# A change to a kernel

A Trainium2 kernel in raw Bass. Each change is traced through the code before it is run; then its result is given, and at the end why.

## The inputs

From the reference program:

~~~python
D_MODEL = 2048
BATCH = 1
SEQ = 256
DEPTH = 1
DEC_BATCH = 8
DEC_SEQ = 8
PAST_LEN = 2048
PAGE_SIZE = 128
N_META = 16
MIX_WIDTH = D_MODEL
GLA_WIDTH = MIX_WIDTH // 2
GLA_HEADS = 4
GLA_DV = GLA_WIDTH // GLA_HEADS
GLA_DK = GLA_DV // 2
GLA_KEY_WIDTH = GLA_HEADS * GLA_DK
GLA_RANK = 16
GLA_GATE_NORM = 16.0
GLA_CHUNK = 64
S5_WIDTH = MIX_WIDTH - GLA_WIDTH
S5_GROUP = 16
S5_GROUPS = S5_WIDTH // S5_GROUP
S5_STATE = 64
N_GROUPS = 4
EXPERTS_PER_GROUP = 8
N_EXPERTS = N_GROUPS * EXPERTS_PER_GROUP
EXPERT_HIDDEN = D_MODEL // 4
TOP_K = 2
EXPERT_BLOCK = 128
EPS = 1e-6
IN_COLS = 2 * GLA_KEY_WIDTH + 2 * GLA_WIDTH + GLA_RANK + S5_WIDTH
kernel_name = 'hymba_gla_s5_hmoe_step'
~~~

The reference program's inputs, by name, type and shape:

~~~text
x_prompt: float32 [1, 256, 2048]
x_sample: float32 [8, 8, 2048]
state_gla: float32 [1, 8, 4, 128, 256]
state_s5_re: float32 [1, 8, 64, 64]
state_s5_im: float32 [1, 8, 64, 64]
meta: float32 [16, 2048]
g_mix: float32 [1, 2048]
w_in: float32 [1, 2048, 4112]
w_gk2: float32 [1, 16, 512]
b_gk: float32 [1, 512]
g_gla: float32 [1, 4, 256]
lam_re: float32 [1, 64, 64]
lam_im: float32 [1, 64, 64]
log_dt: float32 [1, 64]
s5_b_re: float32 [1, 64, 64, 16]
s5_b_im: float32 [1, 64, 64, 16]
s5_c_re: float32 [1, 64, 16, 64]
s5_c_im: float32 [1, 64, 16, 64]
d_skip: float32 [1, 64, 16]
w_glu: float32 [1, 1024, 1024]
b_glu: float32 [1, 1024]
w_out: float32 [1, 2048, 2048]
g_ffn: float32 [1, 2048]
w_rg: float32 [1, 2048, 4]
b_rg: float32 [1, 4]
w_re: float32 [1, 4, 2048, 8]
b_re: float32 [1, 4, 8]
w_gate: float32 [1, 32, 2048, 512]
w_up: float32 [1, 32, 2048, 512]
w_down: float32 [1, 32, 512, 2048]
g_final: float32 [2048]
~~~

## The kernel

This version passes the check below. Parts that the changes do not touch are left out, as marked.

~~~python
import math
from contextlib import ExitStack
import concourse.bass as bass
from concourse import mybir
F32 = mybir.dt.float32
I32 = mybir.dt.int32
U32 = mybir.dt.uint32
BF16 = mybir.dt.bfloat16
ALU = mybir.AluOpType
ACT = mybir.ActivationFunctionType
AX = mybir.AxisListType
D = 2048
KT = D // 128
N_META, SEQ, NSEQ, DSEQ = 16, 256, 8, 8
# ... lines 15 to 20 left out
H, DK, DV = 4, 128, 256
# ... lines 22 to 24 left out
LC = 4
NCK, NPC, NCO, MC = T // LC, NPRE // LC, TO // LC, N_META // LC
# ... lines 27 to 32 left out
SPC = CL // DSEQ
NG, EPG, NE, HID = 4, 8, 32, 512
CAP = 32
EPR = 4
SLOTS = EPR * CAP
NA = 2 * TO
NOVF = (NA - 1) // (CAP + 1)
NROUND = NE // EPR
GPAD = 8
NL = GPAD + NE
NOP = (NOVF + EPR - 1) // EPR
# ... lines 44 to 50 left out
NO_ROW = 4096
# ... lines 52 to 77 left out
class Region:
    def __init__(self, arena, start, size):
        self.arena, self.at, self.end = arena, start, start + size
    def take(self, *shape, parts=128):
        n = int(math.prod(shape))
        a = self.arena[0:parts, self.at:self.at + n]
        self.at += n
        assert self.at <= self.end, (self.at, self.end)
        if len(shape) == 1:
            return a
        names = "abcd"[:len(shape)]
        return a.rearrange(f"p ({' '.join(names)}) -> p {' '.join(names)}", **dict(zip(names[1:], shape[1:])))
# ... lines 90 to 94 left out
def build(nc, A):
    ctx = ExitStack()
    with ctx:
        def sem(name):
            return ctx.enter_context(nc.semaphore(name))
        arena = ctx.enter_context(nc.sbuf_tensor("arena", [128, ARENA], F32))
        ps = ctx.enter_context(nc.psum_tensor("ps", [128, 8, 512], F32))
        SIZE_A, SIZE_B, SIZE_C, SIZE_D = 24576, 8192, 5120, 12288
        at_b = SIZE_A
        at_c = at_b + SIZE_B
        at_d = at_c + SIZE_C
# ... lines 106 to 130 left out
        xr = arena[0:XT_ROWS, at_v:at_v + 3 * D].rearrange("p (t d) -> p t d", t=3)
# ... lines 132 to 146 left out
        Psel = r.take(3, SLOTS)
        slot = r.take(SLOTS)
        destf = r.take(3, 2)
        tokf, toki = r.take(3), r.take(3).bitcast(I32)
        rowid = r.take(1).bitcast(I32)
        fold, slotL = r.take(128), r.take(128)
        Psel2 = Region(arena, r.at, 384).take(3, SLOTS)
        hsel, gfinX = r.take(512), r.take(512)
        xrow0 = Region(arena, at_c + D, D).take(D)
        yq = Region(arena, at_c + D, 512).take(512)
# ... lines 157 to 159 left out
        fold2, x4h = r.take(2, CAP), r.take(EPR)
        r = Region(arena, at_b + D, SIZE_B - D)
        xT = r.take(KT, SLOTS)
        GUs = r.take(HID)
        Hs = r.take(4, CAP)
        HT = r.take(4, CAP)
        xrow = r.take(D)
        rt = Region(arena, at_b + SIZE_B - 1024, 1024)
        mixT = Region(arena, at_c, SIZE_C).take(16, TO)
        r = Region(arena, at_c, SIZE_C)
# ... lines 170 to 176 stand in the diff
        b_ld = r.take(2, NJ * GC)
        prm = r.take(21, NJ)
        r = Region(arena, at_c + 8 * TO, 8 * TO)
        Bt = r.take(2, NJ, 4)
        At = r.take(2, NJ, 17)
        Gm = [r.take(4, 128) for _ in range(2)]
        K0 = r.take(4, 32)
        pad4 = b_ld.rearrange("p r (q i x) -> p r q i x", q=4, i=LC)
        r = Region(arena, at_c + 8 * TO, 512)
# ... lines 186 to 195 left out
        S = r.take(H, DV)
# ... lines 197 to 212 left out
        hrow = Region(arena, at_d, 6144).take(3, D)
        hn = Region(arena, at_d + 6144, 6144).take(3, D)
# ... lines 215 to 225 left out
        r.take(4)
        at_x2 = r.at
        Hp = [r.take(2, 4, NCK + 1) for _ in range(2)]
        dec = [r.take(4, NCK) for _ in range(2)]
        KT_ = r.take(128)
        r = Region(arena, at_x2, 2688)
        Kexp = r.take(SPC, 128)
        Vn = [r.take(DV) for _ in range(2)]
# ... lines 234 to 239 stand in the diff
        br, ssp, hss = r.take(NL), r.take(3, 8), r.take(8)
        hT = [Region(arena, at_d + 6144 + 2 * D + 2 * TO * b, 2 * TO).take(2, TO) for b in range(2)]
        r = rt
        ewt = r.take(3, 2)
        slotp = r.take(1)
        slotpi = r.take(1).bitcast(I32)
        ovexp = r.take(EPR * NOP).bitcast(I32)
        novf = r.take(1).bitcast(I32)
        ssum = r.take(16)
        tri, ones = r.take(128), r.take(128)
        iota32 = r.take(NE)
        iota32i = r.take(NE).bitcast(I32)
        sloti = r.take(SLOTS).bitcast(I32)
        r = Region(arena, at_b + D + KT * SLOTS, 2048)
        Lg = r.take(3, NL)
        gmx, gix, gidx = r.take(3, 8), r.take(3, 8).bitcast(U32), r.take(3, 1)
        off, lem, egrp = r.take(3, NE), r.take(3, NE), r.take(NE)
        v8, ix8, eid = r.take(3, 8), r.take(3, 8).bitcast(U32), r.take(3, 2)
        M, Mx = r.take(3, 2, NE), r.take(3, 2, NE)
        M01 = r.take(3 * NE // 2).bitcast(BF16).rearrange("p (t e) -> p t e", t=3)
# ... lines 260 to 263 left out
        cnt, ov, ovc, t32 = r.take(NE), r.take(NE), r.take(NE), [r.take(NE), r.take(NE)]
        novb = r.take(NE)
        logT = Region(arena, at_b + D, 2 * TO).take(2, TO, parts=NL)
        ovcmp = r.take(EPR * NOP, NE)
        ovf = r.take(EPR * NOP)
# ... lines 269 to 353 left out
        piece_loaded = [sem(f"piece_loaded{i}") for i in range(12)]
        weights_used = sem("weights_used")
        p_step, p_half = sem("p_step"), sem("p_half")
        p_ready = sem("p_ready")
        x_turned = sem("x_turned")
        hn_stored = sem("hn_stored")
        xrow_cleared = sem("xrow_cleared")
        rows_named, row_known, rows_loaded = sem("rows_named"), sem("row_known"), sem("rows_loaded")
        xT_a, xT_b = sem("xT_a"), sem("xT_b")
# ... lines 363 to 366 left out
        out_a, out_b = sem("out_a"), sem("out_b")
        diag_ready = sem("diag_ready")
        spread_done = sem("spread_done")
# ... lines 370 to 373 left out
        gains_loaded = sem("gains_loaded")
        spread_copied = sem("spread_copied")
        small_done = sem("small_done")
# ... lines 377 to 408 left out
        hn_rows = nc.dram_tensor("hn_rows", (TO, D), F32, kind="Internal").ap()
# ... lines 410 to 415 left out
        def _(sp):
# ... lines 417 to 420 left out
            def load_chunk(n):
                kind, i = CHUNKS[n]
                if n >= 2:
                    k0, i0 = CHUNKS[n - 2]
                    if k0 == "out":
                        sp.wait_ge(wout_done, 3 * (i0 + 1))
                    else:
                        sp.wait_ge(proj_done, TIDX[(k0, 2 * i0 + 1)] + 1)
                if kind == "glu":
                    src, dst = w_glu[:, :, 256 * i:256 * i + 256], ring[n % 2][:, 0:2048]
                elif kind == "out":
# ... lines 432 to 435 left out
                if n == 0:
                    for g in range(4):
                        sp.dma_start(dst.rearrange("p (k n) -> p k n", n=256)[:, 4 * g:4 * g + 4], src[:, 4 * g:4 * g + 4])\
                            .then_inc(first_loaded[g] if g < 3 else ring_loaded[0], 16)
                    return
                sp.dma_start(dst.rearrange("p (k n) -> p k n", n=256), src).then_inc(ring_loaded[n % 2], 16)
            def load_rows(dst, src, t):
                for b in range(2):
                    d_, s_ = (v.rearrange("r (a b w) -> r a b w", b=2, w=XW)[:, :, b] for v in (dst, src))
                    sp.dma_start(d_, s_).then_inc(x_loaded[t], 16)
# ... lines 446 to 452 left out
            sp.dma_start(vec_ld[0:8], A["g_gla"][0].rearrange("h (m p) -> (h m) p", p=128)).then_inc(vec_loaded, 16)
            sp.dma_start(d_ld, bc(A["d_skip"][0].rearrange("(j g) x -> j (g x)", g=2).unsqueeze(1), 1, LC))\
                .then_inc(vec_loaded, 16)
            sp.dma_start(vec_ld[8:12], A["b_gk"][0].rearrange("(h p) -> h p", p=128)).then_inc(vec_loaded, 16)
            sp.dma_start(vec_ld[20:36], A["g_ffn"][0].rearrange("(k p) -> k p", p=128)).then_inc(vec_loaded, 16)
            sp.dma_start(vec_ld[12:20], A["b_glu"][0].rearrange("(c p) -> c p", p=128)).then_inc(vec_loaded, 16)
            for r_, name in enumerate(("state_s5_re", "state_s5_im")):
                src = A[name][0].rearrange("b (j g) p -> (b j) (g p)", g=2)
                for m in range(2):
                    sp.dma_start(st_ld[:, 2 * r_ + m, :], src[128 * m:128 * m + 128, :]).then_inc(c_loaded, 16)
            for r_, name in enumerate(("s5_c_re", "s5_c_im")):
                src = A[name][0].rearrange("(c g) x p -> (g x) c p", g=8)
                sp.dma_start(c_ld[:, r_], src).then_inc(c_loaded, 16)
            load_chunk(1)
            for r_, name in enumerate(("s5_b_re", "s5_b_im")):
                src = A[name][0].rearrange("(j g) p c -> (g p) j c", g=2)
                sp.dma_start(b_ld[:, r_, :].rearrange("p (j c) -> p j c", c=GC), src).then_inc(s5_loaded, 16)
            sp.wait_ge(masks_made, 1)
            for x in range(4):
                sp.dma_start(wgk[32 * x:32 * x + RANK], A["w_gk2"][0]).then_inc(small_loaded, 16)
            sp.dma_start(wa[:, :, 0:RANK], w_in[:, :, OFF_A:OFF_A + RANK]).then_inc(small_loaded, 16)
            for n in range(2, CIDX[("out", 2)]):
                load_chunk(n)
                if n == CIDX[("r", 3)]:
                    sp.wait_ge(h_used, NB)
                    for s_ in range(SPC):
                        sp.dma_start(sstate[0][:, s_], A["state_gla"][0, s_].rearrange("h k v -> k h v"))\
                          .then_inc(ss_loaded[0], 16)
                if n == CIDX[("glu", 2)]:
                    sp.wait_ge(proj_done, TIDX[("glu", 0)])
                    for s_ in range(SPC):
                        sp.dma_start(sstate[1][:, s_], A["state_gla"][0, SPC + s_].rearrange("h k v -> k h v"))\
                          .then_inc(ss_loaded[1], 16)
            def expert_weights(e, first, pieces, fine=False):
                step = 1 if fine else 2
                for j in pieces[::step]:
                    if j < 8:
                        name, at = ("w_gate", "w_up")[j // 2 % 2], 2 * (j // 4) + j % 2
                        src, used = A[name][0].rearrange("e (p k) n -> e p (k n)", k=KT), 4 * (j // 4) + 2 * (j % 2) + 2
                    else:
                        src, at, used = A["w_down"][0].rearrange("e (p k) n -> e p (k n)", k=4), j - 8, j + 1
                    if not fine:
                        used += 2 if j < 8 else 1
                    if first is not None:
                        sp.wait_ge(weights_used, 12 * first + (used - 12))
                    sp.dma_start(arena[:, 2048 * j:2048 * (j + step)],
                                 src[bass.ds(e, 1), :, 2048 * at:2048 * (at + step)].rearrange("e p n -> (e p) n"))\
                        .then_inc(piece_loaded[j], 16)
            sp.wait_ge(st_added, 2 * st_count(NCH))
            sp.dma_start(A["new_gla_prompt"][0, 0].rearrange("h k v -> k h v"), S).then_inc(s_stored, 16)
            for i in range(2):
                sp.dma_start(A["new_gla_sample"][0, SPC * i:SPC * i + SPC].rearrange("s h k v -> k s h v"), sstate[i])\
                    .then_inc(states_stored, 16)
            for i in range(2, 8):
                load_chunk(CIDX[("out", i)])
                if i == 2:
                    sp.wait_ge(mix_gla, 2 * (NCH - 1))
# ... lines 510 to 516 stand in the diff
            with sp.Fori(0, NOP) as o:
                with sp.If(n_over > o):
                    for i in range(EPR):
                        e = sp.value_load(ovexp[0:1, bass.ds(EPR * o + i, 1)], min_val=0, max_val=NE - 1)
                        expert_weights(e, EPR * o + (NE - EPR + i), range(12))
                sp.nop()
            for i in range(EPR):
                order = [0, 2, 1, 3, 4, 6, 5, 7, 8, 9, 10, 11] if i == EPR - 1 else range(12)
                expert_weights(NE - EPR + i, EPR * n_over + (NE - EPR + i), order, i == EPR - 1)
            outs = [A["y_prompt"][0, 0:128, :], A["y_prompt"][0, 128:256, :], A["y_sample"].rearrange("b t d -> (b t) d")]
            for t in range(3):
                sp.wait_ge(fin_ready, t + 1)
                sp.dma_start(outs[t], hn[0:TR[t], t, :]).then_inc(y_stored, 16)
            sp.wait_ge(y_scattered, 32)
        @block.gpsimd
        def _(pool):
# ... lines 533 to 611 left out
            for m in (qT, kT):
                st(gp.memset(m[:, 0, :, 0:CL if m is qT else PADT], 0.0))
# ... lines 614 to 680 left out
            for lvl, (tab, w) in enumerate([(None, 0), (Bt, 1), (Bt, 2), (At, 1), (At, 2), (At, 4), (At, 8), (At, 16)]):
# ... lines 682 to 684 left out
                if tab is not None:
# ... lines 686 to 721 left out
            pool.dma_start(gT, A["g_ffn"][0].rearrange("(p k) -> p k", k=KT)).then_inc(gains_loaded, 16)
            pool.dma_start(br[:, 0:NG], A["b_rg"].broadcast_to([128, NG])).then_inc(gains_loaded, 16)
            pool.dma_start(br[:, GPAD:], A["b_re"].rearrange("l g e -> l (g e)").broadcast_to([128, NE])).then_inc(gains_loaded, 16)
# ... lines 725 to 731 left out
            st(gp.iota(sloti, pattern=[[1, SLOTS]], base=0, channel_multiplier=0))
            st(gp.iota(slotpi, pattern=[[0, 1]], base=0, channel_multiplier=1))
            st(gp.iota(toki, pattern=[[-128, 3]], base=NO_ROW, channel_multiplier=-1))
# ... lines 735 to 737 left out
            st(gp.iota(iota32i, pattern=[[1, NE]], base=0, channel_multiplier=0))
# ... lines 739 to 749 left out
            st(gp.tensor_copy(slotL.rearrange("p (x s) -> p x s", x=4), bc(sloti[:, SLOTS - CAP:SLOTS].unsqueeze(1), 1, 4)))
            st(gp.tensor_scalar(slotq, slotp, float(SLOTS * (NROUND - 1)), None, ALU.add))
            st(gp.tensor_tensor(x4h, hmask, iota32[:, 0:EPR], ALU.mult))
            st.sync()
            st(gp.tensor_scalar(slotL, slotL, float(SLOTS * (NROUND - 1)), None, ALU.add))
# ... lines 755 to 760 left out
            pool.sem_inc(rconst, 1)
            for t in range(3):
                pool.wait_ge(hn_ready, t + 1)
                pool.dma_start(hn_rows[128 * t:128 * t + TR[t], :], hn[0:TR[t], t, :]).then_inc(hn_stored, 16)
            pool.wait_ge(logits_done, 1)
            pool.wait_ge(xrow_cleared, 1)
            pool.wait_ge(hn_stored, 48)
            pool.wait_ge(row_known, 1)
# ... lines 769 to 781 stand in the diff
                pool.wait_ge(rows_loaded, 16 * m)
                pool.wait_ge(x_turned, 4 * m)
                pool.indirect_dma_start(out=xrow, out_offset=None, in_=hn_rows,
                                        in_offset=bass.IndirectOffsetOnAxis(ap=rowid, axis=0),
                                        bounds_check=TO - 1, oob_is_err=False).then_inc(rows_loaded, 16)
            pool.wait_ge(rows_ready, 2)
            pool.wait_ge(y_stored, 48)
            pool.wait_ge(yq_final, 1)
            pool.indirect_dma_start(out=A["y_prompt"].rearrange("b t (x d) -> (b t x) d", x=4),
# ... lines 791 to 796 left out
        def _(act):
# ... lines 798 to 809 left out
            sc.activation(prm[:, LR:LDT + 1, :], ps[:, 4, 0:3 * NJ].rearrange("p (a j) -> p a j", a=3), ACT.Copy)\
# ... lines 811 to 814 left out
            def square(t):
# ... lines 816 to 818 left out
                ejunk = arena[0:XT_ROWS, D * (t % 2):D * (t % 2) + D]
# ... lines 820 to 829 left out
            sc.activation(MAG4, pr(X), ACT.Exp, scale=float(LC)).then_inc(trig_ready, 1)
            sc.activation(pr(SI), pr(R_), ACT.Sin).then_inc(trig_ready, 1)
            sc.activation(pr(CO), pr(CARG), ACT.Sin).then_inc(trig_ready, 1)
            def copy_states():
                act.wait_ge(prm_turned, 2)
                sc.activation(dR, ps[:, 4, 5 * NJ:6 * NJ], ACT.Copy).then_inc(vec_ready, 1)
                sc.activation(vecs, ps[:, 4, 3 * NJ:3 * NJ + 20], ACT.Copy).then_inc(vec_ready, 1)
                sc.activation(gT2, ps[:, 4, 3 * NJ + 20:3 * NJ + 36], ACT.Copy).then_inc(vec_ready, 1)
                act.wait_ge(xn_turned, 12)
                sc.activation(h0.rearrange("p r b j -> p (r b j)"), ps[:, 7, :], ACT.Copy).then_inc(h0_ready, 1)
            def copy_c():
                for i in range(4):
                    act.wait_ge(pad_turned, i + 1)
                    out = CT[:, i // 2, 4 * (i % 2):4 * (i % 2) + 4, :].rearrange("p c x -> p (c x)")
                    sc.activation(out, ps[:, CB[i], :], ACT.Copy).then_inc(ct_ready, 1)
            def copy_weights(c):
# ... lines 846 to 848 left out
                for r_ in range(2):
                    sc.activation(BW[c % 2][:, r_].rearrange("p q s -> p (q s)"), ps[:, WB[r_], :], ACT.Copy)\
                      .then_inc(bt_ready, 1)
            def decay(c):
# ... lines 853 to 857 left out
                for q in range(4):
                    j = 4 * c + q
                    sc.activation(dec[c % 2][:, q], s5mask, ACT.Copy, scale=MAG4[:, j:j + 1]).then_inc(dec_ready, 1)
            def keep_last(c):
# ... lines 862 to 864 left out
                for r_ in range(2):
                    st(sc.activation(hl[:, r_, :, 4 * c:4 * c + 4].rearrange("p s q -> p q s"),
                                     hp[:, r_, :, NPC:NCK + 1:DSEQ // LC], ACT.Copy))
                st.sync()
                for r_ in range(2):
                    sc.activation(hp[:, r_, :, NPC:NCK:DSEQ // LC],
                                  h0[:, r_, :, 4 * c:4 * c + 4].rearrange("p s q -> p q s"), ACT.Copy).then_inc(hl_saved, 1)
            def read_y(c):
                act.wait_ge(h_used, c + 1)
                for q in range(4):
                    for i in range(LC):
                        at = zT[32 * q:32 * q + 32, c, i:TO:LC]
                        y = sc.activation(at, ps[32 * i:32 * i + 32, YB[c % 2], NCO * q:NCO * q + NCO], ACT.Copy)
                y.then_inc(y_read, 1)
            def evacuate(p):
# ... lines 880 to 884 left out
                if kind == "u":
                    for q in range(4):
                        for t in range(LC):
                            u = sc.activation(U4[32 * t:32 * t + 32, i, q, :], ps[32 * q:32 * q + 32, p % 2, t:T:LC], ACT.Copy)
                    u.then_inc(proj_read, 1)
                elif kind == "a":
                    act.wait_ge(xn_turned, 12)
                    sc.activation(aT, src, ACT.Copy).then_inc(proj_read, 1)
                elif kind in "qkv":
                    if kind == "v" and i == 0:
                        act.wait_ge(xn_turned, 12)
                    if kind == "q":
                        sc.activation(qT[:, 1:, i, :], src[:, 0:TO].rearrange("p (c i) -> p c i", i=CL), ACT.Copy,
                                      scale=DK ** -0.5).then_inc(proj_read, 1)
# ... lines 899 to 903 left out
                    st(sc.activation(dst[:, 0, h_, PADT:CL], src[:, 0:N_META], ACT.Copy))
                    sc.activation(dst[:, 1:, h_, :], src[:, N_META:].rearrange("p (c i) -> p c i", i=CL), ACT.Copy)\
                      .then_inc(proj_read, 1)
                elif kind == "gk":
# ... lines 908 to 913 left out
                elif kind == "r":
# ... lines 915 to 919 left out
            def gates():
# ... lines 921 to 926 left out
                sc.activation(flat[2], flat[2], ACT.Exp, scale=-1.0).then_inc(gate_abs, 1)
                act.wait_ge(gate_abs, 2)
                sc.activation(flat[2], flat[2], ACT.Ln, bias=1.0).then_inc(gate_abs, 1)
            def gate_factors():
                flat = [x.rearrange("p c h i -> p (c h i)") for x in (bG, eb, en)]
                act.wait_ge(gate_b, 3)
                sc.activation(flat[1], flat[0], ACT.Exp, scale=1.0 / 16).then_inc(gate_exp, 1)
                sc.activation(flat[2], flat[2], ACT.Exp, scale=-1.0 / 16).then_inc(gate_exp, 1)
                act.wait_ge(gate_b, 5)
                sc.activation(flat[0], flat[0], ACT.Exp, scale=1.0 / 16).then_inc(gate_exp, 1)
            def copy_v(c):
# ... lines 938 to 940 left out
                sc.activation(Vn[c % 2], ps[:, 4, 0:DV], ACT.Copy).then_inc(v_copied, 1)
            def read_o(c):
                if c >= 1:
                    act.wait_ge(o_done, c)
                    st(sc.activation(junk, ps[:, 6, 0:DV], ACT.Square, accum_out=gss[:, c - 1:c]))
                    sc.activation(o_all[:, c - 1, :], ps[:, 6, 0:DV], ACT.Copy).then_inc(o_read, 1)
            def scale_o(chunks):
                for c in chunks:
                    sc.activation(o_all[:, c, :], o_all[:, c, :], ACT.Copy, scale=gss[:, 16 + c:17 + c]).then_inc(o_scaled, 1)
# ... lines 950 to 986 left out
            for i in range(2):
                act.wait_ge(hl_turned, i + 1)
                sc.activation(hlT[:, 3 * i:3 * i + 3, :], ps[:, 2 + i, 0:384].rearrange("p (a b) -> p a b", b=128),
                              ACT.Copy).then_inc(hl_copied, 1)
            load_table(ACT.Sqrt)
            for i in range(8):
# ... lines 993 to 998 left out
                for k in range(2):
                    act.wait_ge(hn_turned, 2 * i + k + 1)
                    sc.activation(hT[i % 2][:, k, :], ps[:, 2 + k, 0:TO], ACT.Copy).then_inc(hnT_ready, 1)
            act.wait_ge(logits_done, 1)
            sc.activation(logT[:, 1], ps[64:64 + NL, 7, 0:TO], ACT.Copy).then_inc(logitsT_ready, 1)
# ... lines 1004 to 1006 left out
            def scale_h(t):
                sc.activation(hn[0:TR[t], t, :], hrow[0:TR[t], t, :], ACT.Copy, scale=hss[0:TR[t], 4 + t:5 + t])\
                  .then_inc(hn_ready, 1)
            for t in range(3):
                scale_h(t)
            load_table(ACT.Exp)
            for i in range(2):
                act.wait_ge(ex_in, i + 1)
                x_ = (x4.rearrange("p t g -> p (t g)"), x1.rearrange("p t g -> p (t g)"))[i]
                sc.activation(x_, x_, ACT.Exp).then_inc(ex_out, 1)
# ... lines 1017 to 1022 stand in the diff
                if last:
                    return
                act.wait_ge(weights_used, 12 * (n + 1))
                if not (isinstance(m, int) and m == 0):
                    act.wait_ge(sc_done, 6 * m)
                for x in range(2):
                    sc.activation(Os[CAP * i:CAP * i + CAP, 512 * x:512 * x + 512],
                                  ps[CAP * x:CAP * x + CAP, 6 + i % 2, :], ACT.Copy).then_inc(out_a, 1)
            load_table(ACT.Silu)
# ... lines 1032 to 1035 left out
            with act.Fori(1, NROUND - 2) as m:
# ... lines 1037 to 1040 left out
            for i in range(EPR):
                expert(NROUND - 2, i, None)
            n_over = act.value_load(novf[0:1, 0:1], min_val=0, max_val=NOP)
            with act.Fori(0, NOP) as o:
                with act.If(n_over > o):
                    expert(o + (NROUND - 1), 0, o + (NROUND - 1))
                    for i in range(1, EPR):
# ... lines 1048 to 1064 left out
            sc.activation(hsel, ps[:, 6, :], ACT.Copy).then_inc(hsel_copied, 1)
# ... lines 1066 to 1073 left out
        def _(dve):
            ve = nc.vector
            st = Steps(dve, dve_steps)
            def mean(t):
                v = xss[0:XT_ROWS, t:t + 1]
                dve.wait_ge(xn_sq, t + 1)
                ve.tensor_scalar(v, v, 1.0 / D, EPS, ALU.mult, ALU.add).then_inc(xn_rstd, 1)
# ... lines 1081 to 1220 left out
            def forward(c):
# ... lines 1222 to 1231 left out
                for r_ in range(2):
                    first = P1[:, r_].rearrange("p (q m) -> p q m", q=4)[:, :, NPC:NCK:DSEQ // LC]
                    st(ve.tensor_tensor(first, first, ah0[:, r_, 4 * c:4 * c + 4, :], ALU.add))
# ... lines 1235 to 1383 left out
            ve.memset(xrow0, 0.0).then_inc(xrow_cleared, 1)
# ... lines 1385 to 1389 left out
            ve.tensor_scalar(hss[:, 0:3], hss[:, 0:3], 1.0 / D, EPS, ALU.mult, ALU.add).then_inc(h_rstd, 1)
# ... lines 1391 to 1397 left out
            dve.wait_ge(gains_loaded, 3 * 16)
# ... lines 1399 to 1429 left out
            for k in range(2):
                st(ve.tensor_tensor(M[:, :, k, :], bc(iota32.unsqueeze(1), 1, 3), bc(eid[:, :, k:k + 1], 2, NE), ALU.is_equal))
# ... lines 1432 to 1434 left out
            for t in range(3):
                st(ve.tensor_tensor(Mx[:, t], M[:, t], bc(ps[:, 4, NE * t:NE * t + NE].unsqueeze(1), 1, 2), ALU.mult))
# ... lines 1437 to 1440 left out
            st(ve.scalar_tensor_tensor(out=u2[3], in0=eid, scalar=float(CAP), in1=u2[0], op0=ALU.mult, op1=ALU.add))
            st.sync()
            st(ve.scalar_tensor_tensor(out=u2[4], in0=u2[2], scalar=float(NO_ROW), in1=u2[3], op0=ALU.mult, op1=ALU.add))
# ... lines 1444 to 1450 left out
            st(ve.tensor_copy(cnt, ps[:, 4, 3 * NE:4 * NE]))
# ... lines 1452 to 1466 left out
            dve.wait_ge(rows_named, 1)
            ve.tensor_scalar(rowid, ps[:, 3, 0:1], -1.0, float(NO_ROW), ALU.mult, ALU.add).then_inc(row_known, 1)
            st.sync()
            st(ve.tensor_tensor_scan(ovc, ones[:, 0:NE], ov, 0.0, ALU.mult, ALU.add))
# ... lines 1471 to 1480 left out
            st(ve.tensor_scalar(u2[1], u2[1], float(NE - 1), float(CAP), ALU.add, ALU.mult))
# ... lines 1482 to 1488 left out
            st(ve.tensor_tensor(ovcmp[0:1], bc(ovc[0:1, :].unsqueeze(1), 1, EPR * NOP),
                                bc(iota32[0:1, 0:EPR * NOP].unsqueeze(2), 2, NE), ALU.is_le))
            st(ve.tensor_scalar(novb[0:1], ovc[0:1, NE - 1:NE].broadcast_to([1, NE]), 1.0 / EPR, None, ALU.mult))
# ... lines 1492 to 1495 left out
            st(ve.tensor_scalar(ovf[0:1], ovf[0:1], float(NE - 1), None, ALU.min))
# ... lines 1497 to 1501 left out
            dve.sem_inc(small_done, 1)
            def to_diagonals():
                for t in range(3):
                    for k in range(4):
                        src = (destf, ewt)[k // 2][0:TR[t], t, k % 2:k % 2 + 1]
                        ve.tensor_scalar(diag[0:TR[t], t, k, 0:TR[t]], ident[0:TR[t], 0:TR[t]], src, None, ALU.mult)\
                            .then_inc(diag_ready, 1)
            def spread_copies():
                for i, dst in enumerate((slotB, ewtB)):
                    dve.wait_ge(spread_done, i + 1)
                    ve.tensor_copy(dst, ps[:, 4 + 2 * i:6 + 2 * i, 0:TO]).then_inc(spread_copied, 1)
            def way_back(m, column=slotp):
                if isinstance(m, int) and m == 0:
                    dve.wait_ge(spread_copied, 2)
                elif column is not slotp:
                    dve.wait_ge(wsel_ready, m)
                    dve.wait_ge(sc_done, 6 * m)
                else:
                    dve.wait_ge(whalf, m)
                    ve.tensor_scalar(slotp, slotp, float(SLOTS), None, ALU.add).then_inc(wstep, 1)
                    dve.wait_ge(wstep, m)
                    dve.wait_ge(wsel_ready, m)
                    dve.wait_ge(sc_done, 6 * m)
                ve.scalar_tensor_tensor(out=Wh, in0=slotB, scalar=column, in1=ewtB, op0=ALU.is_equal, op1=ALU.mult)\
                    .then_inc(whalf, 1)
                dve.wait_ge(whalf, m + 1)
                ve.tensor_tensor(Wsel, Wh[:, 0], Wh[:, 1], ALU.add).then_inc(wsel_ready, 1)
            def add_part(m, i, last=False):
                t, j = i // 2, i % 2
                b_ = 2 if last and j else 4
                dve.wait_ge(sc_done, 6 * m + i + 1)
                d_ = hrow[0:TR[t], t, 1024 * j:1024 * j + 1024]
                ve.tensor_tensor(d_, d_, ps[0:TR[t], b_:b_ + 2, :].rearrange("p b c -> p (b c)"), ALU.add)\
# ... lines 1535 to 1555 stand in the diff
                ve.tensor_tensor(HT, Hs, gate_up(i)[:, :, 1, :], ALU.mult)\
# ... lines 1557 to 1565 stand in the diff
                dve.wait_ge(weights_used, 12 * (n + 1))
                if not first:
                    dve.wait_ge(sc_done, 6 * m)
# ... lines 1569 to 1576 stand in the diff
                      .then_inc((xT_a, xT_b)[i % 2], 1)
            def select(m):
                dve.wait_ge(p_ready, 3 * m)
                ve.tensor_scalar(slot, slot, float(SLOTS), None, ALU.add).then_inc(p_step, 1)
                dve.wait_ge(p_step, m)
                for t in range(3):
                    ve.tensor_scalar(Psel[:, t], slot, destf[:, t, 0:1], None, ALU.is_equal).then_inc(p_half, 1)
                dve.wait_ge(p_half, 3 * m + 3)
                for t in range(3):
                    ve.scalar_tensor_tensor(out=Psel[:, t], in0=slot, scalar=destf[:, t, 1:2], in1=Psel[:, t],
                                            op0=ALU.is_equal, op1=ALU.add).then_inc(p_ready, 1)
# ... lines 1588 to 1592 left out
            with dve.Fori(1, NROUND - 2) as m:
# ... lines 1594 to 1598 left out
            for i in range(1, EPR):
                expert(NROUND - 2, i, None, None, NROUND if i == EPR - 1 else None)
            dve.wait_ge(whalf, NROUND - 1)
            ve.tensor_scalar(slotp, slotp, float(SLOTS), None, ALU.add).then_inc(wskip, 1)
            dve.wait_ge(wskip, 1)
            n_over = dve.value_load(novf[0:1, 0:1], min_val=0, max_val=NOP)
            with dve.Fori(0, NOP) as o:
                with dve.If(n_over > o):
                    expert(o + (NROUND - 1), 0, o + (NROUND - 1), None, o + (NROUND + 1))
                    for i in range(1, EPR):
                        expert(o + (NROUND - 1), i, None)
                dve.nop()
            dve.wait_ge(gains_loaded, 4 * 16)
            def last_norm(t):
# ... lines 1613 to 1615 left out
                ve.tensor_scalar(x_, x_, 1.0 / D, EPS, ALU.mult, ALU.add).then_inc(fin_ss[t], 1)
# ... lines 1617 to 1635 left out
            n = EPR * m_last + (EPR - 1)
# ... lines 1637 to 1644 left out
            dve.wait_ge(rows_named, NROUND + 1)
            ve.tensor_copy(wq, ps[:, 1, 1:2]).then_inc(wq_ready, 1)
            ve.tensor_scalar(rowf, ps[:, 1, 0:1], -4.0, 4.0 * NO_ROW, ALU.mult, ALU.add).then_inc(rowf_ready, 1)
# ... lines 1648 to 1651 left out
            ve.tensor_scalar(rowc, rowf, 4.0 * SEQ, 4.0 * NO_ROW, ALU.is_lt, ALU.mult).then_inc(rowf_ready, 1)
# ... lines 1653 to 1660 left out
            ve.tensor_tensor(HT, Hs, gate_up(EPR - 1)[:, :, 1, :], ALU.mult)\
# ... lines 1662 to 1668 left out
            ve.tensor_scalar(ssq[:, 1:2], ps[:, 1, 2:3], 1.0 / D, EPS, ALU.mult, ALU.add).then_inc(yq_root, 1)
# ... lines 1670 to 1677 left out
        def _(pe):
# ... lines 1679 to 1685 left out
            for n in range(12):
# ... lines 1687 to 1690 left out
                for k in range(4):
                    mm = te.transpose(ps[:, XB[n % 4], XT_ROWS * k:XT_ROWS * k + XT_ROWS],
                                      xr[:, t, 4 * g + k:D:KT], ident[0:XT_ROWS, 0:XT_ROWS])
# ... lines 1694 to 1778 left out
            def gla_back(c):
# ... lines 1780 to 1790 left out
                if c:
                    te.matmul(ps[:, 6, 0:DV], PTm[c % 2], Vn[c % 2], start=True, stop=False, skip_group_check=True)
                    for s_ in range(SPC if sample else 1):
                        for h_ in range(H):
# ... lines 1795 to 1797 left out
                            last = s_ == (SPC if sample else 1) - 1
                            mm = te.matmul(ps[rows, 6, 0:DV], lhs, rhs, start=False, stop=last, skip_group_check=True)
# ... lines 1800 to 1829 left out
            for p, (kind, i) in enumerate(TILES):
# ... lines 1831 to 1838 left out
                if n is not None and n >= 1 and i % 2 == 0:
# ... lines 1840 to 1847 left out
                for k in range(kt):
# ... lines 1849 to 1863 left out
                    elif kind == "gk":
# ... lines 1865 to 1915 left out
            for i in range(8):
# ... lines 1917 to 1919 left out
                for t in range(3):
                    if t == 2 and i:
                        pe.wait_ge(h_added, 3 * i)
                    elif i >= 2:
# ... lines 1924 to 1944 left out
            for t in range(4):
                for t2 in range(min(t + 1, 3)):
                    mm = te.matmul(ps[:, 4, NE * t:NE * t + NE], (tri16 if t2 == t else ones16)[0:TR[t2]], M01[0:TR[t2], t2, :],
                                   start=(t2 == 0), stop=(t2 == min(t, 2)))
            mm.then_inc(rank_done, 1)
            def gather(m, quarters=range(4), sel=0):
                pe.wait_ge(p_ready, 3 * (sel + 1))
                pe.wait_ge(hn_ready, 3)
                for i in quarters:
                    if i == 2:
                        pe.wait_ge(xT_a, 2 * m + 1)
                    if i == 3:
                        pe.wait_ge(xT_b, 2 * m + 1)
                    for k in range(4):
                        for t in range(3):
                            mm = te.matmul(ps[:, 2 + i % 2, SLOTS * k:SLOTS * (k + 1)], hn[0:TR[t], t, 4 * i + k:D:KT],
                                           Psel[0:TR[t], t, :], start=(t == 0), stop=(t == 2))
                    mm.then_inc(x_turned, 1)
            def name_first_rows():
# ... lines 1964 to 1966 left out
                mm.then_inc(rows_named, 1)
            def name_rows(m):
                pe.wait_ge(p_ready, 3 * (m + 1))
                for t in range(3):
                    mm = te.matmul(ps[:, 3, 0:1], Psel[0:TR[t], t, :], tokf[0:TR[t], t:t + 1], start=(t == 0), stop=(t == 2))
                mm.then_inc(rows_named, 1)
            def turn_rows(m, loads=None, quarters=range(4)):
                first = isinstance(m, int) and m == 0
                pe.wait_ge(rows_loaded, 16 * (m + 1) if loads is None else 16 * (loads + 1))
                for i in quarters:
                    if i == 2:
                        pe.wait_ge(xT_a, 2 * m + 1)
                    if i == 3:
                        pe.wait_ge(xT_b, 2 * m + 1)
                    for k in range(4):
                        mm = te.transpose(ps[:, 2 + i % 2, SLOTS * k:SLOTS * (k + 1)], (xrow0 if first else xrow)[:, 4 * i + k:D:KT], ident)
                    mm.then_inc(x_turned, 1)
# ... lines 1984 to 1989 stand in the diff
                    if k % 2:
                        mm.then_inc(spread_done, 1)
            def add_back(m, i, last=False):
                t, j = i // 2, i % 2
                b_ = 2 if last and i % 2 else 4
                rows = slice(0, SLOTS - CAP if last else SLOTS)
                if i == 0:
                    if last:
                        pe.wait_ge(sc_added, 6 * m)
                    done = EPR - 1 if last else EPR
                    pe.wait_ge(out_a, 2 * EPR * m + 2 * done)
                    pe.wait_ge(out_b, 2 * EPR * m + 2 * done)
                    pe.wait_ge(wsel_ready, m + 1)
                elif not last:
                    pe.wait_ge(sc_added, 6 * m + i)
                elif i >= 2:
# ... lines 2006 to 2010 left out
            def take_rows(m):
# ... lines 2012 to 2016 left out
                te.matmul(ps[:, 1, 1:2], fold[SLOTS - CAP:SLOTS, :], wrow[SLOTS - CAP:SLOTS], start=True, stop=True)\
                  .then_inc(rows_named, 1)
                pe.wait_ge(last_added, 6)
                for t in range(3):
                    for x in range(4):
                        mm = te.matmul(ps[CAP * x:CAP * x + CAP, 6, :], Psel[0:TR[t], t, CAP * x:CAP * x + CAP],
                                       hrow[0:TR[t], t, 512 * x:512 * x + 512], start=(t == 0), stop=(t == 2))
                mm.then_inc(hsel_done, 1)
            def expert(m, i, inputs, ahead=None, rows_of=None):
                n, first = EPR * m + i, isinstance(m, int) and m == 0
                back = i == 0 and not first
                start = first and not i
# ... lines 2029 to 2035 stand in the diff
                    elif i == 0 and inputs is not None:
                        gather(inputs, range(4), inputs + 1)
                    pe.wait_ge(xT_a, 2 * m + 2)
                    pe.wait_ge(xT_b, 2 * m + 2)
                if last:
                    for x in range(4):
                        add_back(m, x, True)
                for q in range(4):
                    if start:
                        pe.wait_ge((xT_a, xT_b)[q % 2], q // 2 + 1)
                    if last and q == 3:
                        take_rows(m)
# ... lines 2048 to 2056 stand in the diff
                            mm = te.matmul(ps[CAP * x:CAP * x + CAP, 0, :], xT[:, 4 * q + at, CAP * i:CAP * i + CAP],
                                           wpiece[4 * (q // 2) + 2 * up + q % 2][:, HID * at:HID * at + HID],
                                           start=(q == 0 and k == 0), stop=(q == 3 and k == 1))
                        if k == 1:
                            mm.then_inc(weights_used, 2)
                        if back and q in (1, 2):
# ... lines 2063 to 2077 stand in the diff
                    pe.wait_ge(rconst, 2)
                for k in range(4):
                    at = 256 * (i % 2) + 2 * CAP * k
                    mm = te.matmul(ps[:, 1, at:at + 2 * CAP], GUs[:, k:HID:4], fold2.rearrange("p x t -> p (x t)"),
                                   start=True, stop=True)
                mm.then_inc(gu_turned, 1)
# ... lines 2084 to 2090 stand in the diff
                    pe.wait_ge(out_b, 2 * (n - 1))
                for k in range(4):
                    if k % 2 == 0:
                        pe.wait_ge(piece_loaded[8 + k], 16 * (n + 1))
                    elif last:
                        pe.wait_ge(piece_loaded[8 + k], 16)
                    for x in range(4):
                        mm = te.matmul(ps[CAP * x:CAP * x + CAP, 6 + i % 2, :], HT[:, k, :],
# ... lines 2099 to 2104 stand in the diff
            expert(0, 3, 1)
            with pe.Fori(1, NROUND - 2) as m:
                expert(m, 0, None, m + 1)
                expert(m, 1, None)
                expert(m, 2, None)
                expert(m, 3, m + 1)
            expert(NROUND - 2, 0, None, NROUND - 1)
            for i in range(1, EPR):
                expert(NROUND - 2, i, None)
            pe.wait_ge(small_done, 1)
            n_over = pe.value_load(novf[0:1, 0:1], min_val=0, max_val=NOP)
            with pe.Fori(0, NOP) as o:
                with pe.If(n_over > o):
                    expert(o + (NROUND - 1), 0, o + (NROUND - 1))
                    for i in range(1, EPR):
                        expert(o + (NROUND - 1), i, None)
                pe.nop()
            for i in range(EPR):
# ... lines 2123 to 2147 left out
~~~

## The check

Each version is built for the chip and then run in the instruction-level simulator with its race detector on. The run must end, and the outputs must be finite and agree with the reference within bounds. A version can fail by a data race, a semaphore race, a deadlock, NaN or inf, wrong values, a read of memory that it has not written, or a refusal by the build. The simulator fills memory that was never written with NaN and refuses most reads of bytes that still belong to an earlier tile. The race detector takes semaphore waits and drains, with what follows from them, as order. Queue order serves between TensorE's matmuls and transposes, except in the row-tile case below; on another engine it does not order a compute instruction's write after an earlier compute instruction's read, whatever the distance. It also counts as data races, when nothing orders them, two engines on one PSUM bank and 32-partition quadrant, reads included; two matmuls from different row tiles of one tiling mode into one bank and quadrant; and two Pool instructions in which different Q7 cores both read or both write the same 16 partitions, the cores being counted from each operand's start partition. A wait on an engine's compute instruction covers its earlier compute instructions. Most reads of SBUF or PSUM bytes last written under another tensor's name are refused, padding included.

## Change 1, to the kernel above

~~~diff
--- before.py
+++ after.py
@@ -170,7 +170,6 @@
         Os = r.take(D)
         slotB, ewtB = r.take(2, TO), r.take(2, TO)
         Wh, Wsel = r.take(2, TO), r.take(TO)
-        diag = Region(arena, at_c, D).take(3, 4, 128)
         r = Region(arena, at_c, 8 * TO)
         lam_ld = r.take(2, 128, parts=NJ)
         st_ld = r.take(4, 128)
@@ -234,6 +233,7 @@
         gT = gmix
         gfin = Region(arena, at_x2, 2688).take(D)
         hlT = Region(arena, at_x2, 2688).take(6, 128)
+        diag = Region(arena, at_x2, D).take(3, 4, 128)
         r = Region(arena, at_x2 + D, 640)
         Wr = r.take(KT, NL)
         r = Region(arena, at_x + 128, 128)
@@ -510,7 +510,9 @@
                     sp.wait_ge(states_stored, 32)
                 if i < 5:
                     expert_weights(0, None, range(4 * i - 8, 4 * i - 4))
-            with sp.Fori(1, NE - EPR) as e:
+            expert_weights(1, 1, [0, 2, 1, 3, 4, 6, 5, 7], True)
+            expert_weights(1, 1, range(8, 12))
+            with sp.Fori(2, NE - EPR) as e:
                 expert_weights(e, e, range(12))
             sp.wait_ge(small_done, 1)
             n_over = sp.value_load(novf[0:1, 0:1], min_val=0, max_val=NOP)
@@ -769,13 +771,14 @@
             pool.indirect_dma_start(out=xrow0, out_offset=None, in_=hn_rows,
                                     in_offset=bass.IndirectOffsetOnAxis(ap=rowid, axis=0),
                                     bounds_check=TO - 1, oob_is_err=False).then_inc(rows_loaded, 16)
+            pool.wait_ge(small_done, 1)
+            gp.memset(xrow, 0.0).then_inc(xrow_cleared, 1)
+            pool.wait_ge(spread_done, 2)
             pool.wait_ge(gains_loaded, 3 * 16)
             pool.dma_start(gfin, A["g_final"].rearrange("(a d) -> a d", a=1).broadcast_to([128, D])).then_inc(gains_loaded, 16)
             for x in range(4):
                 pool.dma_start(gfinX[CAP * x:CAP * x + CAP], A["g_final"][512 * x:512 * x + 512]
                                .rearrange("(a d) -> a d", a=1).broadcast_to([CAP, 512])).then_inc(gfinX_loaded, 16)
-            pool.wait_ge(small_done, 1)
-            gp.memset(xrow, 0.0).then_inc(xrow_cleared, 1)
             pool.wait_ge(xrow_cleared, 2)
             for m in range(1, NROUND):
                 pool.wait_ge(row_known, m + 1)
@@ -1017,6 +1020,11 @@
             def expert(m, i, inputs, last=False):
                 n = EPR * m + i
                 if isinstance(n, int) and n == 0:
+                    act.wait_ge(gains_loaded, 3 * 16)
+                    act.wait_ge(x_turned, 1)
+                    for k in range(4):
+                        x = sc.activation(xT[:, k, :], ps[:, 2, SLOTS * k:SLOTS * k + SLOTS], ACT.Copy, scale=gT[:, k:k + 1])
+                    x.then_inc(xT_a, 1)
                     act.wait_ge(small_done, 1)
                 act.wait_ge(gu_turned, n + 1)
                 sc.activation(Hs, gate_up(i)[:, :, 0, :], ACT.Silu).then_inc(silu_ready, 1)
@@ -1535,21 +1543,20 @@
                     .then_inc(last_added if last else sc_added, 1)
             def expert(m, i, inputs, ahead=None, sel=None, column=slotp):
                 n, first = EPR * m + i, isinstance(m, int) and m == 0
-                back = i == 0 and not first
+                back, start = i == 0 and not first, first and not i
                 if i == 0 and inputs is not None:
                     x_parts(inputs)
-                    if sel is not None:
+                    if sel is not None and not start:
                         select(sel)
-                    if first:
-                        to_diagonals()
                 if back:
                     for x in range(5):
                         add_part(m - 1, x)
                 dve.wait_ge(weights_used, 12 * n + 8)
                 ve.tensor_copy(GUs, ps[:, 0, :]).then_inc(gu_copied, 1)
-                if ahead is not None:
-                    dve.wait_ge(rows_named, ahead + 1)
-                    ve.tensor_scalar(rowid, ps[:, 3, 0:1], -1.0, float(NO_ROW), ALU.mult, ALU.add).then_inc(row_known, 1)
+                if start:
+                    select(sel)
+                elif ahead is not None:
+                    name_row(ahead)
                 if i and inputs is not None:
                     x_parts(inputs)
                 dve.wait_ge(silu_ready, n + 1)
@@ -1557,9 +1564,9 @@
                     .then_inc(hid_ready, 1)
                 if back:
                     add_part(m - 1, 5)
-                if first and not i:
-                    spread_copies()
-                if i == 0:
+                if start:
+                    to_diagonals()
+                elif i == 0:
                     way_back(m, column)
                 elif sel is not None:
                     select(sel)
@@ -1569,8 +1576,15 @@
                 for x in range(2, 4):
                     ve.tensor_copy(Os[CAP * i:CAP * i + CAP, 512 * x:512 * x + 512],
                                    ps[CAP * x:CAP * x + CAP, 6 + i % 2, :]).then_inc(out_b, 1)
+                if start:
+                    spread_copies()
+                    name_row(ahead)
+                    way_back(m, column)
+            def name_row(m):
+                dve.wait_ge(rows_named, m + 1)
+                ve.tensor_scalar(rowid, ps[:, 3, 0:1], -1.0, float(NO_ROW), ALU.mult, ALU.add).then_inc(row_known, 1)
             def x_parts(m):
-                for i in range(4):
+                for i in range(1 if isinstance(m, int) and m == 0 else 0, 4):
                     dve.wait_ge(x_turned, 4 * m + i + 1)
                     ve.tensor_tensor(xT[:, 4 * i:4 * i + 4], ps[:, 2 + i % 2, :].rearrange("p (k t) -> p k t", k=4),
                                      bc(gT[:, 4 * i:4 * i + 4].unsqueeze(2), 2, SLOTS), ALU.mult)\
@@ -1984,6 +1998,9 @@
             def spread():
                 pe.wait_ge(diag_ready, 12)
                 for k in range(4):
+                    if k == 2:
+                        pe.wait_ge(out_a, 2)
+                        pe.wait_ge(out_b, 2)
                     for t in range(3):
                         mm = te.matmul(ps[:, 4 + k, 128 * t:128 * t + TR[t]], ones[0:TR[t], :],
                                        diag[0:TR[t], t, k, 0:TR[t]], start=True, stop=True)
@@ -2029,7 +2046,7 @@
                 last = rows_of is not None and i == EPR - 1
                 if start:
                     name_first_rows()
-                    turn_rows(0, None, range(2))
+                    gather(0, range(1))
                 else:
                     if rows_of is not None and i == 0:
                         turn_rows(m, rows_of)
@@ -2048,9 +2065,9 @@
                     if q % 2 == 0:
                         pe.wait_ge(piece_loaded[2 * q], 16 * (n + 1))
                         pe.wait_ge(piece_loaded[2 * q + 2], 16 * (n + 1))
-                    elif last:
-                        pe.wait_ge(piece_loaded[2 * q - 1], 16)
-                        pe.wait_ge(piece_loaded[2 * q + 1], 16)
+                    elif last or (first and i == 1):
+                        pe.wait_ge(piece_loaded[2 * q - 1], 32 if last else 16)
+                        pe.wait_ge(piece_loaded[2 * q + 1], 32 if last else 16)
                     for k in range(2):
                         for x in range(4):
                             up, at = x // 2, 2 * k + x % 2
@@ -2063,15 +2080,15 @@
                             add_back(m - 1, 2 * (q - 1) + k)
                         if last and q < 2 and k == 1:
                             add_back(m, 4 + q, True)
-                    if start and q < 2:
-                        turn_rows(0, None, range(2 + q, 3 + q))
-                if start:
-                    spread()
-                elif back:
+                    if start and q == 0:
+                        turn_rows(0, None, range(1, 3))
+                    if start and q == 1:
+                        turn_rows(0, None, range(3, 4))
+                if back:
                     add_back(m - 1, 4)
                 elif i and inputs is not None:
                     turn_rows(inputs)
-                if ahead is not None:
+                if ahead is not None and not start:
                     name_rows(ahead)
                 pe.wait_ge(gu_copied, n + 1)
                 if start:
@@ -2084,7 +2101,7 @@
                 if back:
                     add_back(m - 1, 5)
                 pe.wait_ge(hid_ready, n + 1)
-                if start:
+                if first and i == 1:
                     pe.wait_ge(spread_copied, 2)
                 elif not first or i >= 2:
                     pe.wait_ge(out_a, 2 * (n - 1))
@@ -2099,6 +2116,9 @@
                                        wpiece[8 + k][:, 512 * x:512 * x + 512],
                                        start=(k == 0), stop=(k == 3))
                     mm.then_inc(weights_used, 1)
+                if start:
+                    spread()
+                    name_rows(ahead)
             expert(0, 0, 0, 1)
             expert(0, 1, None)
             expert(0, 2, None)
~~~

### Trace

1. The diff, hunk by hunk.
- a, b: `diag` moves from `at_c` to `at_x2`, 1536 words, over `gfin` (2048 words), `hlT`, `Kexp`, `Vn`, `Hp`, `dec`.
- c: SP loads expert 1's pieces 0 to 7 one at a time (`fine`), 8 to 11 in pairs; `Fori` starts at 2. Touches `piece_loaded`, `weights_used`.
- d: Pool's `xrow` memset moves before the `gfin` DMA; new `wait_ge(spread_done, 2)`.
- e: ACT writes `xT[:, 0:4]` from bank 2 for n = 0 and increments `xT_a`.
- f to h: DVE reorders `select`, `to_diagonals`, `spread_copies`, `name_row`, `way_back` for the start expert; `x_parts(0)` skips quarter 0.
- i: `spread` waits on `out_a`, `out_b` at k = 2.
- j: `gather(0, range(1))` replaces `turn_rows(0, None, range(2))`.
- k: odd-piece waits become 16 for expert 1, 32 for the last.
- l to n: `turn_rows` quarters regrouped; `spread`, `name_rows` move behind the down matmuls; the `spread_copied` wait moves to i = 1.

2. Piece counts. With `fine`, n = 1: j = 0 waits on 12 + 2 − 12 = 2, j = 1 on 4, j = 2 on 2, j = 4 on 6, j = 7 on 8. PE adds 2 per q; q = 0 reads pieces 0, 2, q = 1 reads 1, 3, q = 3 reads 5, 7. Each overwrite follows its reader. Even pieces still get 16 per expert, so 16(n + 1) holds. Pieces 1, 3, 5, 7 reach 16 at expert 1 and 32 at the last expert. Pieces 9, 11 load singly only for the last, so `wait_ge(piece_loaded[8 + k], 16)` stays right. The counts close.

3. Quarter 0. `gather(0, range(1))` waits on `p_ready` 3 and `hn_ready` 3, writes bank 2, and brings `x_turned` to 1. What supplies `p_ready` 3 stands in left-out lines; `name_first_rows` is left out too. ACT waits on `x_turned` 1 and `gains_loaded` 48, reads bank 2 with an SBUF pointer scale, which is legal, and sets `xT_a` to 1. PE q = 0 waits on `xT_a` 1. Could 48 be met by the `gfin` increment? That DMA issues behind Pool's own `wait_ge(gains_loaded, 3 * 16)`, so 48 means the first three loads. Whether earlier users of `xT`'s bytes (`logT`) are finished: PE's `p_ready` wait follows the DVE routing chain, whose `logT` reads are left out.

4. Quarters 1 to 3. After q = 0, `turn_rows` waits on `rows_loaded` 16, writes bank 3 (`x_turned` 2), then bank 2 behind `xT_a` 1 (`x_turned` 3). DVE i = 1 reads bank 3 (`xT_b` 1), i = 2 reads bank 2 (`xT_a` 2). Can ACT's and DVE's `xT_a` increments swap? DVE's waits on `x_turned` 3, which follows PE's wait on `xT_a` 1. After q = 1, which waited on `xT_b` 1, quarter 3 fills bank 3; `xT_b` reaches 2. Totals match round 1's `2 * m + 1` = 3. Layouts agree: both use `4 * i + k:D:KT`.

5. `select(1)` rewrites `Psel` after `weights_used` 8, which follows the gather on PE; the Trainium skill, "TensorE: Matmul & The Clock Gate", states that matmuls start and end in program order. `name_rows(1)` waits on `p_ready` 6 and writes `ps[:, 3, 0:1]`; DVE's last bank 3 read is behind `xT_b` 2, awaited at q = 3. `name_row(1)` rewrites `rowid`; the first indirect DMA is covered by `rows_loaded` 16 on PE, then `rows_named` 2. Ordered.

6. `diag`. DVE writes it after the `HT` multiply; PE reads it behind `diag_ready` 12; the `gfin` DMA waits on `spread_done` 2, carried by the last `spread` matmul. `Wr` starts at `at_x2 + D`, clear of 1536 words. The stores out of `hlT` are left out; the move itself is covered on both printed sides.

7. Banks 6, 7 in `spread`. k = 2, 3 wait on `out_a` 2 and `out_b` 2, expert 0's reads of bank 6. `spread_copies` reads banks 4, 5 behind `spread_done` 1 and 6, 7 behind 2. Expert 1's down matmul into bank 7 waits on `spread_copied` 2; expert 2's into bank 6 follows it in PE order. ACT's bank 6 read precedes DVE's through `out_a` 2 and `spread_done` 2. ACT's bank 7 read follows `weights_used` 24. No pair overlaps.

8. Deadlock? DVE: `hid_ready` 1, diagonals, `weights_used` 12, `out_b`, `spread_done`. PE: `hid_ready` 1, down matmuls, `diag_ready` 12, `out_a`/`out_b` 2, `p_ready` 6. Pool's first gather precedes its new waits; round 1's gather needs `row_known` 2, produced within expert 0. No cycle forms.

9. Aliases at `at_c`. `Os` holds words 0 to 2047; `slotB` starts at `at_c + D` with 2·TO words, then `ewtB`, `Wh`, `Wsel`. TO = 256 + 64 = 320: 2048 + 7·320 = 4288, under 5120. `xrow0 = Region(arena, at_c + D, D)` covers 2048 to 4095, over `slotB`, `ewtB`, `Wh`. Are those written before `xrow0` is fully read? The last read is quarter 3's transposes; `spread_done` 1 comes from later PE matmuls, so `spread_copies` and `way_back(0)` follow. Closed. `Os` no longer shares bytes with `diag`, which removes a hazard.

10. Removed wait: expert 0's down matmul into bank 6 no longer waits on `spread_copied`. Earlier bank 6 readers include `read_o` on ACT, which precedes the Silu for n = 0; `hid_ready` 1 follows `silu_ready` 1, and a wait on a compute instruction covers the engine's earlier compute instructions. `spread` writes bank 4 later than before; DVE's reads of bank 4 (`cnt`, `Mx`) precede the diagonals that `diag_ready` 12 covers.

11. Neighbours of the new ACT block. It stands before `wait_ge(small_done, 1)`, so it runs during the routing tail. It writes `xT[:, 0:4]`, words 0 to 511 from `at_b + D`; `Lg`, `M`, `ovcmp` start at `at_b + D + 2048`, clear of it. `logT` overlaps: 640 words, and ACT itself wrote `logT[:, 1]`, words 320 to 639, signalled on `logitsT_ready`. Its readers and any other DVE use of banks 2 and 3 around `p_ready` 3 are left out. DVE's printed read of bank 3 for `rowid` is another bank than ACT's bank 2. PE's quarter 1 write to bank 3 follows `rows_loaded` 16, which follows `row_known` 1.

12. `first and i == 1` now takes the `spread_copied` branch; for i = 1 the old `elif` was false too, so no `out_a` wait is lost. Pool's memset still precedes `wait_ge(xrow_cleared, 2)`; DVE's increment was awaited earlier.

13. Weighing. The printed lines show no unordered pair, no count mismatch and no cycle. The riskiest new access is the `gfin` DMA over `diag`, closed by `pool.wait_ge(spread_done, 2)`; next is `spread` into bank 6, closed by the `out_a`, `out_b` waits. The remaining risk is a data race in left-out lines, on `logT` or `hlT` bytes. The version is expected to pass.

Verdict before the run: it passes the check (chance of passing: 72 in 100).

### Result

The version passed the check. It also gave the right result on a Trainium2 chip.

## Why change 1 passed

A near version failed with a data race:

~~~text
RaceCondition: Single-core race (core 0)
WRITE(arena) without proper synchronization with prior op READ(arena) which is PE instruction #1850, but this WRITE is only synchronized with PE instructions through #1847.
Prior Instruction I-5955 :  PE Matmult out=[dt.float32@ps_set+2304:[[4096, 128], [1, 64]]] in=[dt.float32@arena_set+33792:[[53188, 64], [1, 64]], dt.float32@arena_set+31917:[[53188, 64], [1, 128]]] start_tensor_calc=True stop_tensor_calc=True tile_size=(64, 128) tile_position=(0, 0) 
Current Instruction I-3129 : DVE TensorCopy wait:S[weights_used]>=12 out=[dt.float32@arena_set+33792:[[53188, 32], [1, 512]]] in=[dt.float32@ps_set+265216:[[4096, 32], [1, 512]]]  update:S[out_b]++1
~~~

From that version to this one:

~~~diff
--- before.py
+++ after.py
@@ -171,5 +171,4 @@
         slotB, ewtB = r.take(2, TO), r.take(2, TO)
         Wh, Wsel = r.take(2, TO), r.take(TO)
-        diag = Region(arena, at_c, D).take(3, 4, 128)
         r = Region(arena, at_c, 8 * TO)
         lam_ld = r.take(2, 128, parts=NJ)
@@ -235,4 +234,5 @@
         gfin = Region(arena, at_x2, 2688).take(D)
         hlT = Region(arena, at_x2, 2688).take(6, 128)
+        diag = Region(arena, at_x2, D).take(3, 4, 128)
         r = Region(arena, at_x2 + D, 640)
         Wr = r.take(KT, NL)
@@ -772,4 +772,7 @@
                                     in_offset=bass.IndirectOffsetOnAxis(ap=rowid, axis=0),
                                     bounds_check=TO - 1, oob_is_err=False).then_inc(rows_loaded, 16)
+            pool.wait_ge(small_done, 1)
+            gp.memset(xrow, 0.0).then_inc(xrow_cleared, 1)
+            pool.wait_ge(spread_done, 2)
             pool.wait_ge(gains_loaded, 3 * 16)
             pool.dma_start(gfin, A["g_final"].rearrange("(a d) -> a d", a=1).broadcast_to([128, D])).then_inc(gains_loaded, 16)
@@ -777,6 +780,4 @@
                 pool.dma_start(gfinX[CAP * x:CAP * x + CAP], A["g_final"][512 * x:512 * x + 512]
                                .rearrange("(a d) -> a d", a=1).broadcast_to([CAP, 512])).then_inc(gfinX_loaded, 16)
-            pool.wait_ge(small_done, 1)
-            gp.memset(xrow, 0.0).then_inc(xrow_cleared, 1)
             pool.wait_ge(xrow_cleared, 2)
             for m in range(1, NROUND):
~~~

The weakest place is `diag`, because `spread()` now issues after expert 0's down matmuls. The deciding rule comes from the check: a wait on an engine's compute instruction covers that instruction and earlier compute instructions, not later ones.

In the near version `diag` and `Os` both start at `at_c` = 24576 + 8192 = 32768. The message's address 33792 is `at_c` + 1024. That is `diag[0:64, 2, 0, 0:64]`, read by I-5955, the `spread` matmul k = 0, t = 2 into bank 4. It is also `Os[0:32, 1024:1536]`, written by I-3129, the DVE copy x = 2 from bank 6. That copy waits only on `weights_used` 12, which covers PE through #1847, and the read is #1850.

The original kernel had the same alias, but `spread()` issued before the down matmuls, so `weights_used` 12 covered its reads.

`diag = Region(arena, at_x2, D).take(3, 4, 128)` removes the overlap with `Os` and puts `diag` under `gfin`. `pool.wait_ge(spread_done, 2)` holds the `gfin` DMA until the last `spread` matmul, k = 3, completes. A version with `diag` at `at_x2` and without that wait is not shown.

The trace in hindsight. Step 9 decided it: "`Os` no longer shares bytes with `diag`, which removes a hazard". That is the pair in the near version's message, though the step gave it one line and step 13 did not name it. Step 6 closed the new location with `spread_done` 2. Step 9's list under `xrow0` omits `Wsel`, words 3968 to 4287; its argument on `way_back(0)` covers that too.

Steps 3, 6 and 11 rested on left-out lines (`p_ready` 3, `hlT` stores, `logT` readers). Step 10's list of earlier bank 6 readers was a guess. TO = 320 is not printed, but it agrees with the 64 rows at t = 2 in the message: 128 + 128 + 64. The pass settles the `logT` and `hlT` doubts for the race detector.

To carry over. When a matmul block moves behind the matmul whose increment another engine waits on, list every buffer that aliases the block's SBUF operands and check that semaphore waits or drains, with what follows from them, order each later writer after the block's last read; a wait on the increment of that matmul or of a later compute instruction of TensorE serves. If the operand is relocated, repeat the check for the buffers at its new address.
